# Prompt retention state: a DRAM scratch copy of one head's V operand, reloaded for an extra matmul in the next head

A Trainium2 kernel in Tile, reviewed for correctness before it was run.

## The reference

~~~python
import jax, jax.numpy as jnp
from jax import lax
import numpy as np
D_MODEL = 2048
BATCH = 1
SEQ = 256
DEPTH = 1
DEC_BATCH = 8
DEC_SEQ = 4
PAST_LEN = 2048
PAGE_SIZE = 128
N_RET_HEADS = 8
RET_DK = D_MODEL // N_RET_HEADS
RET_DV = 2 * RET_DK
D_RET_QK = N_RET_HEADS * RET_DK
D_RET_V = N_RET_HEADS * RET_DV
RET_CHUNK = 128
ROPE_BASE = 10000.0
D_CONV = D_MODEL
CONV_W = 3
D_FF = 5632
FFN_CONV_W = 3
EPS = 1e-6
D_IN = 2 * D_RET_QK + 2 * D_RET_V + 3 * D_CONV + 2 * D_MODEL
kernel_name = "retnet_shortconv_convffn_hybrid_step"
def rmsnorm(x, g):
    xf = x.astype(jnp.float32)
    y = xf * lax.rsqrt(jnp.mean(xf * xf, axis=-1, keepdims=True) + EPS)
    return (y * g.astype(jnp.float32)).astype(x.dtype)
def rotary(x, pos):
    half = x.shape[-1] // 2
    inv = ROPE_BASE ** (-jnp.arange(half, dtype=jnp.float32) / half)
    ang = pos.astype(jnp.float32)[:, None] * inv[None, :]
    cos = jnp.cos(ang)[None, :, None, :]
    sin = jnp.sin(ang)[None, :, None, :]
    xf = x.astype(jnp.float32)
    x1, x2 = xf[..., :half], xf[..., half:]
    return jnp.concatenate([x1 * cos - x2 * sin, x2 * cos + x1 * sin], axis=-1)
def causal_dwconv(u, buf, w):
    T = u.shape[1]
    width = w.shape[0]
    up = jnp.concatenate([buf.astype(u.dtype), u], axis=1)
    out = sum(w[i] * up[:, i:i + T] for i in range(width))
    return out, up[:, T:]
def retention_chunk(S, q, k, v, log_g):
    C = q.shape[2]
    i = jnp.arange(C, dtype=jnp.float32)
    diff = i[:, None] - i[None, :]
    causal = diff >= 0
    decay = jnp.where(causal[None], jnp.exp(log_g[:, None, None] * jnp.where(causal, diff, 0.0)[None]), 0.0)
    scores = jnp.einsum('bhid,bhjd->bhij', q, k) * decay[None]
    inner = jnp.einsum('bhij,bhje->bhie', scores, v)
    cross = jnp.einsum('bhid,bhde->bhie', q, S) * jnp.exp(log_g[:, None] * (i + 1.0))[None, :, :, None]
    k_dec = k * jnp.exp(log_g[:, None] * (C - 1.0 - i))[None, :, :, None]
    S_new = jnp.exp(log_g * C)[None, :, None, None] * S + jnp.einsum('bhjd,bhje->bhde', k_dec, v)
    return S_new, inner + cross
def retention(q, k, v, s0, chunk, log_g):
    B, H, T, _ = q.shape
    n = T // chunk
    def blocks(a):
        return jnp.moveaxis(a.reshape(B, H, n, chunk, a.shape[-1]), 2, 0)
    def step(S, qkv):
        return retention_chunk(S, qkv[0], qkv[1], qkv[2], log_g)
    s_new, o = lax.scan(step, s0, (blocks(q), blocks(k), blocks(v)))
    o = jnp.moveaxis(o, 0, 2).reshape(B, H, T, v.shape[-1])
    return o, s_new
def hybrid_layer(x, pos, s_ret, s_conv, s_ffn, chunk,
                 g_pre_mix, w_in, conv_w, p_ret, p_conv, w_o, g_post_mix,
                 g_pre_ffn, w_up, w_gate, ffn_conv_w, ffn_conv_b, w_down, g_post_ffn):
    B, T, _ = x.shape
    h = rmsnorm(x, g_pre_mix)
    z = h @ w_in
    cuts = np.cumsum([D_RET_QK, D_RET_QK, D_RET_V, D_RET_V, D_CONV, D_CONV, D_CONV, D_MODEL]).tolist()
    q, k, v, g_ret, gb, gc, hc, gate_a, gate_b = jnp.split(z, cuts, axis=-1)
    log_g = jnp.log1p(-jnp.exp2(-5.0 - jnp.arange(N_RET_HEADS, dtype=jnp.float32)))
    qr = rotary(q.reshape(B, T, N_RET_HEADS, RET_DK), pos)
    kr = rotary(k.reshape(B, T, N_RET_HEADS, RET_DK), pos) * (RET_DK ** -0.5)
    vh = v.reshape(B, T, N_RET_HEADS, RET_DV).astype(jnp.float32)
    o, s_ret_new = retention(qr.transpose(0, 2, 1, 3), kr.transpose(0, 2, 1, 3), vh.transpose(0, 2, 1, 3),
                             s_ret.astype(jnp.float32), chunk, log_g)
    o = o * lax.rsqrt(jnp.mean(o * o, axis=-1, keepdims=True) + EPS)
    o = o.transpose(0, 2, 1, 3).reshape(B, T, D_RET_V).astype(x.dtype)
    y_a = (jax.nn.silu(g_ret) * o) @ p_ret
    conv_out, s_conv_new = causal_dwconv(gc * hc, s_conv, conv_w)
    y_b = (gb * conv_out) @ p_conv
    m = jax.nn.sigmoid(gate_a) * y_a + jax.nn.sigmoid(gate_b) * y_b
    x = x + rmsnorm(m @ w_o, g_post_mix)
    h2 = rmsnorm(x, g_pre_ffn)
    u, s_ffn_new = causal_dwconv(h2 @ w_up, s_ffn, ffn_conv_w)
    f = (jax.nn.gelu(u + ffn_conv_b, approximate=True) * (h2 @ w_gate)) @ w_down
    x = x + rmsnorm(f, g_post_ffn)
    return x, s_ret_new.astype(s_ret.dtype), s_conv_new.astype(s_conv.dtype), s_ffn_new.astype(s_ffn.dtype)
def setup_inputs(seed: int = 0) -> dict:
    key = jax.random.key(seed)
    ks = jax.random.split(key, 20)
    f32 = jnp.float32
    def nrm(k, shape, scale):
        return jax.random.normal(k, shape, f32) * scale
    def gain(k, n):
        return 1.0 + 0.1 * jax.random.normal(k, (DEPTH, n), f32)
    return {
        "x_prompt": nrm(ks[0], (BATCH, SEQ, D_MODEL), 1.0),
        "x_sample": nrm(ks[1], (DEC_BATCH, DEC_SEQ, D_MODEL), 1.0),
        "state_ret": nrm(ks[2], (DEPTH, DEC_BATCH, N_RET_HEADS, RET_DK, RET_DV), 0.05),
        "state_conv": nrm(ks[3], (DEPTH, DEC_BATCH, CONV_W - 1, D_CONV), 1.0),
        "state_ffn": nrm(ks[4], (DEPTH, DEC_BATCH, FFN_CONV_W - 1, D_FF), 1.0),
        "g_pre_mix": gain(ks[5], D_MODEL),
        "w_in": nrm(ks[6], (DEPTH, D_MODEL, D_IN), D_MODEL ** -0.5),
        "conv_w": nrm(ks[7], (DEPTH, CONV_W, D_CONV), CONV_W ** -0.5),
        "p_ret": nrm(ks[8], (DEPTH, D_RET_V, D_MODEL), D_RET_V ** -0.5),
        "p_conv": nrm(ks[9], (DEPTH, D_CONV, D_MODEL), D_CONV ** -0.5),
        "w_o": nrm(ks[10], (DEPTH, D_MODEL, D_MODEL), D_MODEL ** -0.5),
        "g_post_mix": gain(ks[11], D_MODEL),
        "g_pre_ffn": gain(ks[12], D_MODEL),
        "w_up": nrm(ks[13], (DEPTH, D_MODEL, D_FF), D_MODEL ** -0.5),
        "w_gate": nrm(ks[14], (DEPTH, D_MODEL, D_FF), D_MODEL ** -0.5),
        "ffn_conv_w": nrm(ks[15], (DEPTH, FFN_CONV_W, D_FF), FFN_CONV_W ** -0.5),
        "ffn_conv_b": nrm(ks[16], (DEPTH, D_FF), 0.02),
        "w_down": nrm(ks[17], (DEPTH, D_FF, D_MODEL), D_FF ** -0.5),
        "g_post_ffn": gain(ks[18], D_MODEL),
    }
def reference(x_prompt, x_sample, state_ret, state_conv, state_ffn,
              g_pre_mix, w_in, conv_w, p_ret, p_conv, w_o, g_post_mix,
              g_pre_ffn, w_up, w_gate, ffn_conv_w, ffn_conv_b, w_down, g_post_ffn):
    pos_p = jnp.arange(SEQ, dtype=jnp.int32)
    pos_s = PAST_LEN + jnp.arange(DEC_SEQ, dtype=jnp.int32)
    yp, ys = x_prompt, x_sample
    rp, cp, fp, rs, cs, fs = [], [], [], [], [], []
    for l in range(DEPTH):
        w = (g_pre_mix[l], w_in[l], conv_w[l], p_ret[l], p_conv[l], w_o[l], g_post_mix[l],
             g_pre_ffn[l], w_up[l], w_gate[l], ffn_conv_w[l], ffn_conv_b[l], w_down[l], g_post_ffn[l])
        z_ret = jnp.zeros((BATCH, N_RET_HEADS, RET_DK, RET_DV), state_ret.dtype)
        z_conv = jnp.zeros((BATCH, CONV_W - 1, D_CONV), state_conv.dtype)
        z_ffn = jnp.zeros((BATCH, FFN_CONV_W - 1, D_FF), state_ffn.dtype)
        yp, a, b, c = hybrid_layer(yp, pos_p, z_ret, z_conv, z_ffn, RET_CHUNK, *w)
        ys, d, e, f = hybrid_layer(ys, pos_s, state_ret[l], state_conv[l], state_ffn[l], DEC_SEQ, *w)
        rp.append(a); cp.append(b); fp.append(c)
        rs.append(d); cs.append(e); fs.append(f)
    return (yp, ys, jnp.stack(rp), jnp.stack(cp), jnp.stack(fp), jnp.stack(rs), jnp.stack(cs), jnp.stack(fs))
_drawn_inputs = setup_inputs
def setup_inputs(seed=0):
    import zlib
    import numpy as np
    out = dict(_drawn_inputs(seed))
    spreads = {}
    factors = {'ffn_conv_b': 4.895}
    for name, (base, spread) in spreads.items():
        noise = np.random.default_rng([zlib.crc32(name.encode()), seed]).standard_normal(out[name].shape)
        drawn = base * np.exp(spread * noise) if base else spread * noise
        out[name] = __import__('jax').numpy.asarray(drawn.astype(out[name].dtype))
    for name, factor in factors.items():
        out[name] = (out[name] * factor).astype(out[name].dtype)
    return out
~~~

## The kernel before

This version passed the check below.

~~~python
import math
from contextlib import ExitStack
import numpy as np
import concourse.bass as bass
import concourse.tile as tile
from concourse import mybir
from concourse.masks import make_identity
from concourse._compat import with_exitstack
F32 = mybir.dt.float32
F32R = mybir.dt.float32r
AF = mybir.ActivationFunctionType
ALU = mybir.AluOpType
PSUM = bass.MemoryType.PSUM
P = 128
D_MODEL = 2048
SEQ = 256
DEC_B = 8
DEC_T = 4
PAST = 2048
NS = DEC_B * DEC_T
N = SEQ + NS
H = 8
DK = 256
DV = 512
D_FF = 5632
EPS = 1e-6
KT = D_MODEL // P
NF = D_FF // P
FH = NF // 2
NST = 5
J = 4
G2 = DEC_B // J
LAG = 2
PADW = 2 + SEQ + DEC_B * (DEC_T + 2)
CW = PADW - 2
LOG_G = np.log1p(-np.exp2(np.float32(-5.0) - np.arange(H, dtype=np.float32))).astype(np.float32)
def _exp32(x):
    return np.exp(x.astype(np.float64)).astype(np.float32)
G_STEP = _exp32(LOG_G * np.float32(DEC_T))
LINE = 128
class Pool:
    def __init__(self, pool):
        self.pool = pool
    def tile(self, shape, dtype, **kw):
        n = math.prod(shape[1:])
        each = LINE // 4
        if n % each == 0:
            return self.pool.tile(shape, dtype, **kw)
        t = self.pool.tile([shape[0], -(-n // each) * each], dtype, **kw)[:, :n]
        if len(shape) == 2:
            return t
        axes = " ".join(f"d{i}" for i in range(1, len(shape)))
        return t.rearrange(f"p ({axes}) -> p {axes}", **{f"d{i}": shape[i] for i in range(2, len(shape))})
@with_exitstack
def tile_hybrid_step(ctx: ExitStack, tc: tile.TileContext, a, o):
    nc = tc.nc
    V, S, G, T = nc.vector, nc.scalar, nc.gpsimd, nc.tensor
    cp = Pool(ctx.enter_context(tc.tile_pool(name="cp", bufs=1)))
    top = ctx.enter_context(tc.tile_pool(name="top", bufs=1, side="right"))
    top.tile([P, 24], F32, name="spare")
    wp = Pool(ctx.enter_context(tc.tile_pool(name="wp", bufs=3)))
    ps = ctx.enter_context(tc.tile_pool(name="ps", bufs=3, space=PSUM))
    def psum(tag, name):
        return ps.tile([P, 512], F32, tag=tag, name=name, bufs=3 if tag == "acc" else 5)
    def const(name, shape):
        t = cp.tile(shape, F32, name=name)
        nc.sync.dma_start(out=t, in_=a[name])
        return t
    n_unit = [0]
    def wunit(src, pieces, step=1024):
        u = n_unit[0]
        n_unit[0] += 1
        raw = wp.tile([P, 2048], F32, tag="raw", name=f"raw{u}")
        nc.sync.dma_start(out=raw[:, : sum(pieces)], in_=src)
        parts = []
        at = 0
        for i, n in enumerate(pieces):
            wh = wp.tile([P, 1024], F32R, tag="wh", name=f"wh{u}_{i}")
            wl = wp.tile([P, 1024], F32R, tag="wl", name=f"wl{u}_{i}")
            for c in range(0, n, step):
                to, of = slice(c, min(c + step, n)), slice(at + c, at + min(c + step, n))
                S.copy(wh[:, to], raw[:, of])
                V.tensor_tensor(out=wl[:, to], in0=raw[:, of], in1=wh[:, to].bitcast(F32), op=ALU.subtract)
            at += n
            parts += [(wh[:, c : c + P], wl[:, c : c + P]) for c in range(0, n, P)]
        return parts
    HALVES = (1024, 1024)
    def mm3(out, lh, ll, rh, rl, first, last):
        T.matmul(out, lh, rh, start=first, stop=False)
        T.matmul(out, lh, rl, start=False, stop=False)
        T.matmul(out, ll, rh, start=False, stop=last)
    def gemm(out, parts, ops):
        n = len(parts)
        for i, ((wh, wl), x) in enumerate(zip(parts, ops, strict=True)):
            mm3(out, wh, wl, x[:, 0, :], x[:, 1, :], i == 0, i == n - 1)
    def split(op, src, scale=None):
        if scale is None:
            S.copy(op[:, 0, :], src)
            V.tensor_tensor(out=op[:, 1, :], in0=src, in1=op[:, 0, :].bitcast(F32), op=ALU.subtract)
        else:
            S.mul(op[:, 0, :], src, scale)
            V.scalar_tensor_tensor(
                out=op[:, 1, :], in0=src, scalar=scale, in1=op[:, 0, :].bitcast(F32),
                op0=ALU.mult, op1=ALU.subtract,
            )
    def samp(t):
        return t.rearrange("p (b t) -> p b t", t=DEC_T)
    ident = cp.tile([P, P], F32, name="ident")
    make_identity(nc, ident)
    ones = cp.tile([P, P], F32, name="ones")
    V.memset(ones, 1.0)
    mhalf = cp.tile([P, 4], F32, name="mhalf")
    V.memset(mhalf, -0.5)
    def rstd_rows(sums, cols, rows, width, name):
        t = cp.tile([P, 4], F32, tag="rs", name=f"rs_{name}", bufs=4)
        r = cp.tile([P, 4], F32, tag="rr", name=f"rr_{name}", bufs=4)
        V.tensor_scalar(
            out=t[:rows, :cols], in0=sums, scalar1=1.0 / width, scalar2=EPS, op0=ALU.mult, op1=ALU.add
        )
        G.tensor_tensor(out=r[:rows, :cols], in0=t[:rows, :cols], in1=mhalf[:rows, :cols], op=ALU.pow)
        return r
    mean = cp.tile([P, 1], F32, name="mean")
    V.memset(mean, 1.0 / D_MODEL)
    LAST = N - P
    CHUNKS = ((0, 0, P, 0), (1, P, P, 0), (2, LAST, NS, P - NS))
    def rstd_tokens(sq, name):
        st = psum("r", f"st_{name}")
        for c, at, _, _ in CHUNKS:
            T.matmul(st[:, c : c + 1], sq[:, at : at + P], mean, start=True, stop=True)
        tt = cp.tile([P, 3], F32, tag="stt", name=f"stt_{name}", bufs=2)
        V.tensor_scalar(out=tt, in0=st[:, 0:3], scalar1=EPS, scalar2=None, op0=ALU.add)
        r = cp.tile([P, 3], F32, tag="str", name=f"str_{name}", bufs=2)
        G.tensor_tensor(out=r, in0=tt, in1=mhalf[:, 0:3], op=ALU.pow)
        return r
    def rstd_bcast(r, name):
        dg = cp.tile([P, N], F32, tag="stdg", name=f"stdg_{name}")
        rb = psum("r", f"strb_{name}")
        for c, _, n, skip in CHUNKS:
            to = slice(P * c, P * c + n)
            V.tensor_scalar(out=dg[:, to], in0=ident[:, skip:], scalar1=r[:, c : c + 1],
                            scalar2=None, op0=ALU.mult)
            T.matmul(rb[:, to], ones, dg[:, to], start=True, stop=True)
        return rb[:, :N]
    hstack = ExitStack()
    hp = Pool(hstack.enter_context(tc.tile_pool(name="hp", bufs=1)))
    hops = [hp.tile([P, 2, N], F32R, name=f"hop{k}") for k in range(KT)]
    acca = [hp.tile([P, N], F32, name=f"acca{k}") for k in range(KT)]
    rstd1 = hp.tile([P, N], F32, name="rstd1")
    warm = cp.tile([P, 4], F32, name="warm")
    S.activation(warm, mhalf, AF.Tanh)
    g1 = const("g1", [P, KT])
    pre = {}
    sq_acc = acca[0]
    with tc.tile_pool(name="xp", bufs=1) as xpool:
        xp = Pool(xpool)
        FIRST = (0, 1, 16)
        xt = xp.tile([P, KT, N], F32, name="xt")
        raws = [xp.tile([P, 2048], F32, name=f"raw_s{u}") for u in FIRST]
        whs = [xp.tile([P, 2048], F32R, name=f"wh_s{u}") for u in FIRST]
        wls = [xp.tile([P, 2048], F32R, name=f"wl_s{u}") for u in FIRST]
        accs = [psum("r" if i == 0 else "acc", f"a_s{u}") for i, u in enumerate(FIRST)]
        pieces = ((0, 2), (2, 4), (4, 8), (8, 12), (12, 16))
        for k0, k1 in pieces:
            nc.sync.dma_start(out=xt[:, k0:k1, :], in_=a["xT"][:, k0:k1, :])
            w = slice(P * k0, P * k1)
            for raw, u in zip(raws, FIRST, strict=True):
                nc.sync.dma_start(out=raw[:, w], in_=a["w_in"][u][:, w])
        for k0, k1 in pieces:
            w = slice(P * k0, P * k1)
            for k in range(k0, k1):
                S.activation(hops[k][:, 0, :], xt[:, k, :], AF.Copy, scale=g1[:, k : k + 1])
                V.scalar_tensor_tensor(
                    out=hops[k][:, 1, :], in0=xt[:, k, :], scalar=g1[:, k : k + 1],
                    in1=hops[k][:, 0, :].bitcast(F32), op0=ALU.mult, op1=ALU.subtract,
                )
            for i, raw in enumerate(raws):
                S.copy(whs[i][:, w], raw[:, w])
                V.tensor_tensor(out=wls[i][:, w], in0=raw[:, w], in1=whs[i][:, w].bitcast(F32),
                                op=ALU.subtract)
                for k in range(k0, k1):
                    c = slice(P * k, P * k + P)
                    mm3(accs[i][:, :N], whs[i][:, c], wls[i][:, c], hops[k][:, 0, :], hops[k][:, 1, :],
                        k == 0, k == KT - 1)
        for i, u in enumerate(FIRST):
            pre[u] = accs[i]
        for k0, k1 in pieces[1:]:
            if k0 == 2:
                k0 = 0
            sq = xp.tile([P, 4, N], F32, tag="sq", name=f"sq{k0}", bufs=1)
            S.square(sq, xt[:, k0:k1, :])
            for j in range(4):
                if k0 == 0 and j == 0:
                    G.tensor_copy(out=sq_acc, in_=sq[:, 0, :])
                else:
                    G.tensor_tensor(out=sq_acc, in0=sq_acc, in1=sq[:, j, :], op=ALU.add)
    def project(col, name):
        if col in pre:
            return pre.pop(col)
        parts = wunit(a["w_in"][col], HALVES)
        acc = psum("acc", name)
        gemm(acc[:, :N], parts, hops)
        return acc
    r1 = rstd_tokens(sq_acc, "n1")
    pre[17] = project(17, "a_s17")
    S.copy(rstd1, rstd_bcast(r1, "n1"))
    spstack = ExitStack()
    sp = Pool(spstack.enter_context(tc.tile_pool(name="sp", bufs=1, side="right")))
    astack = ExitStack()
    ap_ = Pool(astack.enter_context(tc.tile_pool(name="ap", bufs=1)))
    bmask = sp.tile([P, DEC_B], F32, name="bmask")
    nc.sync.dma_start(out=bmask, in_=a["bmask"])
    qpad = sp.tile([P, 2, G2, J, 32], F32, name="qpad")
    V.memset(qpad, 0.0)
    spad = sp.tile([P, P], F32R, name="spad")
    V.memset(spad.bitcast(F32), 0.0)
    def rows(t):
        return t.rearrange("p (j x) -> p j x", j=J)[:, :, : G2 * DEC_T].rearrange("p j (g t) -> p g j t", g=G2)
    def toks(t):
        return t.rearrange("p (g j t) -> p g j t", g=G2, j=J)
    sel = sp.tile([P, NS], F32, name="sel")
    V.tensor_copy(out=toks(sel), in_=rows(ident))
    cos = ap_.tile([P, N], F32, name="cos")
    sin = ap_.tile([P, N], F32, name="sin")
    nc.sync.dma_start(out=cos, in_=a["cos"])
    nc.sync.dma_start(out=sin, in_=a["sin"])
    kdec = ap_.tile([P, H, 3], F32, name="kdec")
    nc.sync.dma_start(out=kdec, in_=a["kdec"])
    qdec = ap_.tile([P, H, NS], F32, name="qdec")
    nc.sync.dma_start(out=qdec, in_=a["qdec"])
    V.tensor_tensor(out=cos, in0=cos, in1=rstd1, op=ALU.mult)
    V.tensor_tensor(out=sin, in0=sin, in1=rstd1, op=ALU.mult)
    class Head:
        pass
    def qk_unit(hd, s, j):
        h = hd.h
        if s == 0 and j == 0:
            hd.rot = ap_.tile([P, 4, N], F32, tag="rot", name=f"rot{h}")
        if j == 0:
            hd.raw = ap_.tile([P, 2, N], F32, tag="rt", name=f"qk{h}_{s}", bufs=3)
        raw = hd.raw
        acc = project((0, 16)[s] + 2 * h + j, f"a_qk{h}_{s}{j}")
        S.copy(raw[:, j, :], acc[:, :N])
        if j == 0:
            return
        tmp = ap_.tile([P, 2, N], F32, tag="rt", name=f"rt{h}_{s}", bufs=3)
        V.tensor_tensor(out=tmp[:, 0, :], in0=raw[:, 1, :], in1=sin, op=ALU.mult)
        V.tensor_tensor(out=tmp[:, 1, :], in0=raw[:, 0, :], in1=sin, op=ALU.mult)
        dst = hd.rot[:, 2 * s : 2 * s + 2, :]
        V.tensor_tensor(out=dst, in0=raw, in1=cos.unsqueeze(1).to_broadcast([P, 2, N]), op=ALU.mult)
        V.tensor_tensor(out=dst[:, 0, :], in0=dst[:, 0, :], in1=tmp[:, 0, :], op=ALU.subtract)
        V.tensor_tensor(out=dst[:, 1, :], in0=dst[:, 1, :], in1=tmp[:, 1, :], op=ALU.add)
    def qk_split(hd):
        h, rot = hd.h, hd.rot
        hd.qkh = ap_.tile([P, 4, SEQ], F32R, tag="ph", name=f"qkh{h}")
        hd.qkl = ap_.tile([P, 4, SEQ], F32R, tag="pl", name=f"qkl{h}")
        S.copy(hd.qkh, rot[:, :, :SEQ])
        V.tensor_tensor(out=hd.qkl, in0=rot[:, :, :SEQ], in1=hd.qkh.bitcast(F32), op=ALU.subtract)
        hd.krep = ap_.tile([P, 2, 4, NS], F32, tag="krep", name=f"krep{h}")
        S.copy(hd.krep, rot[:, 2:4, SEQ:].unsqueeze(2).to_broadcast([P, 2, 4, NS]))
    def v_unit(hd, e):
        if e == 0:
            hd.vT = ap_.tile([P, 4, SEQ + 4 * NS], F32, tag="vT", name=f"vT{hd.h}")
        acc = project(32 + 4 * hd.h + e, f"a_v{hd.h}_{e}")
        V.tensor_tensor(out=hd.vT[:, e, :SEQ], in0=acc[:, :SEQ], in1=rstd1[:, :SEQ], op=ALU.mult)
        V.tensor_tensor(
            out=hd.vT[:, e, SEQ:].rearrange("p (r n) -> p r n", r=4),
            in0=acc[:, SEQ:N].unsqueeze(1).to_broadcast([P, 4, NS]),
            in1=rstd1[:, SEQ:N].unsqueeze(1).to_broadcast([P, 4, NS]), op=ALU.mult,
        )
    def g_unit(hd, e):
        h = hd.h
        acc = project(64 + 4 * h + e, f"a_g{h}_{e}")
        gr = ap_.tile([P, N], F32, tag="gr", name=f"gr{h}_{e}")
        V.tensor_tensor(out=gr, in0=acc[:, :N], in1=rstd1, op=ALU.mult)
        th = ap_.tile([P, N], F32, tag="th", name=f"th{h}_{e}")
        S.activation(th, gr, AF.Tanh, scale=0.5)
        sge = sp.tile([P, N], F32, tag="sg", name=f"sg{h}_{e}", bufs=4)
        V.scalar_tensor_tensor(out=sge, in0=th, scalar=1.0, in1=gr, op0=ALU.add, op1=ALU.mult)
        hd.sg.append(sge)
    def scores(hd):
        h, qkh, qkl, rot = hd.h, hd.qkh, hd.qkl, hd.rot
        mask = ap_.tile([P, N], F32, tag="mask", name=f"mask{h}")
        nc.sync.dma_start(out=mask, in_=a["mask"][h])
        sc0 = psum("r", f"sc0_{h}")
        for dt in range(2):
            mm3(sc0[:, :SEQ], qkh[:, 2 + dt, :P], qkl[:, 2 + dt, :P], qkh[:, dt, :], qkl[:, dt, :],
                dt == 0, dt == 1)
        sc1 = psum("r", f"sc1_{h}")
        for dt in range(2):
            mm3(sc1[:, :P], qkh[:, 2 + dt, P:], qkl[:, 2 + dt, P:], qkh[:, dt, P:], qkl[:, dt, P:],
                dt == 0, dt == 1)
        scs = psum("r", f"scs_{h}")
        for dt in range(2):
            T.matmul(scs[:, :NS], hd.krep[:, dt].rearrange("p r n -> p (r n)"), rot[:, dt, SEQ:],
                     start=dt == 0, stop=dt == 1)
        sm = ap_.tile([P, 3 * P], F32, tag="sm", name=f"sm{h}")
        V.tensor_tensor(out=sm[:, :SEQ], in0=sc0[:, :SEQ], in1=mask[:, :SEQ], op=ALU.mult)
        V.tensor_tensor(out=sm[:, SEQ:], in0=sc1[:, :P], in1=mask[:, :P], op=ALU.mult)
        sms = ap_.tile([P, NS], F32, tag="sms", name=f"sms{h}")
        V.tensor_tensor(out=sms, in0=scs[:, :NS], in1=mask[:, SEQ:], op=ALU.mult)
        hd.smh = ap_.tile([P, 3 * P], F32R, tag="smh", name=f"smh{h}")
        hd.sml = ap_.tile([P, 3 * P], F32R, tag="sml", name=f"sml{h}")
        S.copy(hd.smh, sm)
        V.tensor_tensor(out=hd.sml, in0=sm, in1=hd.smh.bitcast(F32), op=ALU.subtract)
        S.copy(rows(spad), toks(sms))
        for q in (1, 3):
            r = slice(32 * q, 32 * q + 32)
            V.tensor_tensor(out=rows(spad)[r], in0=toks(sms)[r], in1=rows(spad)[r].bitcast(F32),
                            op=ALU.subtract)
    def q_pad(hd):
        h, rot = hd.h, hd.rot
        for g in range(G2):
            at = J * DEC_T * g
            V.tensor_tensor(
                out=qpad[:, :, g, :, DEC_T * g : DEC_T * g + DEC_T],
                in0=rot[:, 0:2, SEQ + at : SEQ + at + J * DEC_T].rearrange("p d (j t) -> p d j t", j=J),
                in1=qdec[:, h, at : at + J * DEC_T].rearrange("p (j t) -> p j t", j=J)
                .unsqueeze(1).to_broadcast([P, 2, J, DEC_T]), op=ALU.mult,
            )
    def v_trans(hd):
        h = hd.h
        hd.vh = ap_.tile([P, 2, DV], F32R, tag="ph", name=f"vh{h}")
        hd.vl = ap_.tile([P, 2, DV], F32R, tag="pl", name=f"vl{h}")
        hd.vs = sp.tile([P, DV], F32R, tag="vs", name=f"vs{h}")
        for c in range(3):
            tp = psum("r", f"tv{h}_{c}")
            for e in range(4):
                T.transpose(tp[:, P * e : P * e + P], hd.vT[:, e, P * c : P * c + P], ident)
            if c < 2:
                S.copy(hd.vh[:, c, :], tp)
                V.tensor_tensor(out=hd.vl[:, c, :], in0=tp, in1=hd.vh[:, c, :].bitcast(F32),
                                op=ALU.subtract)
            else:
                S.copy(hd.vs, tp)
                V.tensor_tensor(out=hd.vs[64:, :], in0=tp[64:, :], in1=hd.vs[64:, :].bitcast(F32),
                                op=ALU.subtract)
    def k_trans(hd):
        h = hd.h
        hd.kh = ap_.tile([P, 2, DK], F32R, tag="kh", name=f"kh{h}")
        hd.kl = ap_.tile([P, 2, DK], F32R, tag="kl", name=f"kl{h}")
        hd.ks = sp.tile([P, DK], F32R, tag="ks", name=f"ks{h}")
        for c in range(3):
            tp = psum("r", f"tk{h}_{c}")
            for dt in range(2):
                src = hd.rot[:, 2 + dt, P * c : P * c + P] if c < 2 else hd.krep[:, dt].rearrange("p r n -> p (r n)")
                T.transpose(tp[:, P * dt : P * dt + P], src, ident)
            dec = kdec[:, h, c : c + 1]
            if c < 2:
                S.activation(hd.kh[:, c, :], tp[:, :DK], AF.Copy, scale=dec)
                V.scalar_tensor_tensor(out=hd.kl[:, c, :], in0=tp[:, :DK], scalar=dec,
                                       in1=hd.kh[:, c, :].bitcast(F32), op0=ALU.mult, op1=ALU.subtract)
            else:
                S.activation(hd.ks, tp[:, :DK], AF.Copy, scale=dec)
                for q in (1, 3):
                    r = slice(32 * q, 32 * q + 32)
                    V.scalar_tensor_tensor(out=hd.ks[r, :], in0=tp[r, :DK], scalar=dec[r],
                                           in1=hd.ks[r, :].bitcast(F32), op0=ALU.mult, op1=ALU.subtract)
    def prompt_out(hd):
        h = hd.h
        hd.ss = sp.tile([P, 4], F32, tag="ss", name=f"ss{h}", bufs=2)
        pos = []
        for c in range(2):
            po = psum("r", f"o{h}_{c}")
            for j in range(c + 1):
                col = P * c if j == 0 else SEQ
                mm3(po, hd.smh[:, col : col + P], hd.sml[:, col : col + P], hd.vh[:, j, :], hd.vl[:, j, :],
                    j == 0, j == c)
            ot = sp.tile([P, DV], F32, tag="on", name=f"on{h}_{c}", bufs=2)
            S.activation(ot, po, AF.Square, accum_out=hd.ss[:, c : c + 1])
            pos.append((po, ot))
        rr = rstd_rows(hd.ss[:, 0:2], 2, P, DV, f"p{h}")
        for c, (po, ot) in enumerate(pos):
            S.activation(ot, po, AF.Copy, scale=rr[:, c : c + 1])
            hd.on.append(ot)
    def prompt_state(hd):
        h = hd.h
        for dt in range(2):
            pst = psum("r", f"pst{h}_{dt}")
            for c in range(2):
                mm3(pst, hd.kh[:, c, P * dt : P * dt + P], hd.kl[:, c, P * dt : P * dt + P],
                    hd.vh[:, c, :], hd.vl[:, c, :], c == 0, c == 1)
            so = ap_.tile([P, DV], F32, tag="so", name=f"so{h}_{dt}", bufs=2)
            S.copy(so, pst)
            nc.sync.dma_start(out=o["ret_p"][h, P * dt : P * dt + P, :], in_=so)
    def state_load(hd, b):
        st = sp.tile([P, 2, DV], F32, tag="st", name=f"st{hd.h}_{b}", bufs=NST)
        nc.sync.dma_start(out=st, in_=a["state"][hd.h, b])
        hd.st[b] = st
    def state_cross(hd, g):
        if g == 0:
            hd.pso = psum("r", f"pso{hd.h}")
        for dt in range(2):
            for j in range(J):
                T.matmul(hd.pso[32 * j : 32 * j + 32, :], qpad[:, dt, g, j, :], hd.st[J * g + j][:, dt, :],
                         start=g == 0 and dt == 0, stop=g == G2 - 1 and dt == 1)
        if g == 0:
            T.matmul(hd.pso, spad, hd.vs, start=False, stop=False)
    def state_update(hd, b):
        h, st = hd.h, hd.st[b]
        kb = sp.tile([P, DK], F32R, tag="kb", name=f"kb{h}_{b}", bufs=2)
        S.activation(kb, hd.ks.bitcast(F32), AF.Copy, scale=bmask[:, b : b + 1])
        for dt in range(2):
            pu = psum("r", f"pu{h}_{b}{dt}")
            T.matmul(pu, kb[:, P * dt : P * dt + P], hd.vs, start=True, stop=True)
            V.scalar_tensor_tensor(out=st[:, dt, :], in0=st[:, dt, :], scalar=float(G_STEP[h]),
                                   in1=pu, op0=ALU.mult, op1=ALU.add)
        nc.sync.dma_start(out=o["ret_s"][h, b], in_=st)
    def state_batch(hd, b):
        if b == 0:
            for j in range(J):
                state_load(hd, j)
        if b % J == 0:
            state_cross(hd, b // J)
        state_update(hd, b)
        if b + J < DEC_B:
            state_load(hd, b + J)
    def sample_out(hd):
        h = hd.h
        os_ = sp.tile([P, DV], F32, tag="os", name=f"os{h}")
        S.activation(os_, hd.pso, AF.Square, accum_out=hd.ss[:, 2:3])
        rs = rstd_rows(hd.ss[:, 2:3], 1, P, DV, f"s{h}")
        S.activation(os_, hd.pso, AF.Copy, scale=rs[:, 0:1])
        hd.os = os_
    def gated(hd):
        h = hd.h
        for e in range(4):
            tp = psum("r", f"to{h}_{e}")
            for c in range(2):
                T.transpose(tp[:, P * c : P * c + P], hd.on[c][:, P * e : P * e + P], ident)
            T.matmul(tp[:, SEQ:N], hd.os[:, P * e : P * e + P], sel, start=True, stop=True)
            y = sp.tile([P, N], F32, tag="y", name=f"y{h}_{e}", bufs=2)
            V.tensor_tensor(out=y, in0=tp[:, :N], in1=hd.sg[e], op=ALU.mult)
            op = sp.tile([P, 2, N], F32R, tag="yop", name=f"yop{h}_{e}", bufs=4)
            split(op, y, 0.5)
            hd.yops.append(op)
    def p_ret_unit(hd, g):
        h = hd.h
        parts = wunit(a["p_ret"][h, g], HALVES)
        for j in range(4):
            n = 4 * g + j
            acc = psum("acc", f"a_p{h}_{n}")
            gemm(acc[:, :N], parts[4 * j : 4 * j + 4], hd.yops)
            if h == 0:
                S.copy(acca[n], acc[:, :N])
            else:
                V.tensor_tensor(out=acca[n], in0=acc[:, :N], in1=acca[n], op=ALU.add)
    def tail(hd):
        for b in range(DEC_B):
            yield lambda b=b: state_batch(hd, b)
        yield lambda: sample_out(hd)
        yield lambda: gated(hd)
        for g in range(4):
            yield lambda g=g: p_ret_unit(hd, g)
    def run(steps, n):
        for _ in range(n):
            f = next(steps, None)
            if f is not None:
                f()
    rest = iter(())
    for h in range(H):
        hd = Head()
        hd.h, hd.sg, hd.on, hd.yops, hd.st = h, [], [], [], {}
        for i, (s, j) in enumerate(((0, 0), (0, 1), (1, 0), (1, 1))):
            qk_unit(hd, s, j)
            run(rest, 1)
        qk_split(hd)
        for e, n in enumerate((1, 2, 1, 1)):
            v_unit(hd, e)
            run(rest, n)
        scores(hd)
        run(rest, 1)
        q_pad(hd)
        g_unit(hd, 0)
        k_trans(hd)
        g_unit(hd, 1)
        v_trans(hd)
        run(rest, 1)
        prompt_out(hd)
        g_unit(hd, 2)
        run(rest, 1)
        prompt_state(hd)
        g_unit(hd, 3)
        run(rest, 2)
        rest = tail(hd)
    astack.close()
    bstack = ExitStack()
    bp = Pool(bstack.enter_context(tc.tile_pool(name="bp", bufs=1)))
    convw = bp.tile([P, 3, KT], F32, name="convw")
    nc.sync.dma_start(out=convw, in_=a["convw"])
    sconv = bp.tile([P, KT, DEC_B, 2], F32, name="sconv")
    nc.sync.dma_start(out=sconv, in_=a["sconv"])
    convo = bp.tile([P, KT, 18], F32, name="convo")
    rsq = bp.tile([P, N], F32, name="rsq")
    V.tensor_tensor(out=rsq, in0=rstd1, in1=rstd1, op=ALU.mult)
    NPAD = 3
    pads = [bp.tile([P, PADW], F32, name=f"bpad{i}") for i in range(NPAD)]
    for t in pads:
        V.memset(t[:, 0:2], 0.0)
    def pad_views(t):
        return t[:, 2 : 2 + SEQ], t[:, 2 + SEQ :].rearrange("p (b t) -> p b t", t=DEC_T + 2)
    def conv_views(t):
        return t[:, :SEQ], t[:, SEQ + 2 : SEQ + 2 + DEC_B * (DEC_T + 2) - 2]
    def dwconv(t, w, k, pool, name, bias=None):
        c = pool.tile([P, PADW], F32, tag="cv", name=name, bufs=2)
        if bias is None:
            V.tensor_scalar(out=c[:, :CW], in0=t[:, :CW], scalar1=w[:, 0, k : k + 1], scalar2=None,
                            op0=ALU.mult)
        else:
            V.tensor_scalar(out=c[:, :CW], in0=t[:, :CW], scalar1=w[:, 0, k : k + 1], scalar2=bias,
                            op0=ALU.mult, op1=ALU.add)
        for i in (1, 2):
            V.scalar_tensor_tensor(out=c[:, :CW], in0=t[:, i : i + CW], scalar=w[:, i, k : k + 1],
                                   in1=c[:, :CW], op0=ALU.mult, op1=ALU.add)
        return c
    def csamp(c):
        return c[:, 2 + SEQ :].rearrange("p (b t) -> p b t", t=DEC_T + 2)[:, :, :DEC_T]
    bops = []
    for k in range(KT):
        if k == KT // 2:
            run(rest, 16)
            spstack.close()
            mstack = ExitStack()
            mp = Pool(mstack.enter_context(tc.tile_pool(name="mp", bufs=1, side="right")))
            bp2 = Pool(bstack.enter_context(tc.tile_pool(name="bp2", bufs=1)))
        acc = project(112 + k, f"a_c{k}")
        cs = bp.tile([P, N], F32, tag="cs", name=f"cs{k}", bufs=2)
        V.tensor_tensor(out=cs, in0=acc[:, :N], in1=rsq, op=ALU.mult)
        run(rest, 1)
        acc = project(128 + k, f"a_h{k}")
        t = pads[k % NPAD]
        tpr, tsa = pad_views(t)
        G.tensor_copy(out=tsa[:, :, 0:2], in_=sconv[:, k])
        V.tensor_tensor(out=tpr, in0=acc[:, :SEQ], in1=cs[:, :SEQ], op=ALU.mult)
        V.tensor_tensor(out=tsa[:, :, 2:], in0=samp(acc[:, SEQ:N]), in1=samp(cs[:, SEQ:]), op=ALU.mult)
        G.tensor_copy(out=convo[:, k, 0:2], in_=tpr[:, SEQ - 2 :])
        G.tensor_copy(out=convo[:, k, 2:].rearrange("p (b t) -> p b t", t=2), in_=tsa[:, :, DEC_T:])
        c = dwconv(t, convw, k, bp, f"bc{k}")
        run(rest, 1)
        acc = project(96 + k, f"a_b{k}")
        bs = bp.tile([P, N], F32, tag="bs", name=f"bs{k}", bufs=2)
        V.tensor_tensor(out=bs, in0=acc[:, :N], in1=rstd1, op=ALU.mult)
        V.tensor_tensor(out=bs[:, :SEQ], in0=bs[:, :SEQ], in1=c[:, :SEQ], op=ALU.mult)
        V.tensor_tensor(out=samp(bs[:, SEQ:]), in0=samp(bs[:, SEQ:]), in1=csamp(c), op=ALU.mult)
        op = (bp if k < KT // 2 else bp2).tile([P, 2, N], F32R, name=f"bop{k}")
        split(op, bs)
        bops.append(op)
        run(rest, 1)
    nc.sync.dma_start(out=o["conv"], in_=convo)
    mops = []
    for n in range(KT):
        parts = []
        for s, col in enumerate((144, 160)):
            acc = project(col + n, f"a_gt{n}_{s}")
            gr = bp2.tile([P, N], F32, tag="gr2", name=f"gr2_{n}_{s}", bufs=2)
            V.tensor_tensor(out=gr, in0=acc[:, :N], in1=rstd1, op=ALU.mult)
            th = bp2.tile([P, N], F32, tag="th2", name=f"th2_{n}_{s}", bufs=3)
            S.activation(th, gr, AF.Tanh, scale=0.5)
            parts.append(th)
        V.scalar_tensor_tensor(out=acca[n], in0=parts[0], scalar=1.0, in1=acca[n], op0=ALU.add, op1=ALU.mult)
        pw = wunit(a["p_conv"][n], HALVES)
        acc = psum("acc", f"a_yb{n}")
        gemm(acc[:, :N], pw, bops)
        mb = bp2.tile([P, N], F32, tag="mb", name=f"mb{n}", bufs=2)
        V.scalar_tensor_tensor(out=mb, in0=parts[1], scalar=1.0, in1=acc[:, :N], op0=ALU.add, op1=ALU.mult)
        V.tensor_tensor(out=mb, in0=mb, in1=acca[n], op=ALU.add)
        op = mp.tile([P, 2, N], F32R, name=f"mop{n}")
        split(op, mb, 0.5)
        mops.append(op)
    bstack.close()
    hstack.close()
    xp1 = Pool(ctx.enter_context(tc.tile_pool(name="x1p", bufs=1)))
    x1 = xp1.tile([P, KT, N], F32, name="x1")
    for q in range(4):
        nc.sync.dma_start(out=x1[:, 4 * q : 4 * q + 4, :], in_=a["xT"][:, 4 * q : 4 * q + 4, :])
    g2 = const("g2", [P, KT])
    g3 = const("g3", [P, KT])
    g4 = const("g4", [P, KT])
    hops2 = [xp1.tile([P, 2, N], F32R, name=f"h2op{k}") for k in range(KT)]
    rb3 = xp1.tile([P, N], F32, name="rb3")
    cstack = ExitStack()
    ccp = Pool(cstack.enter_context(tc.tile_pool(name="ccp", bufs=1)))
    mix = [ccp.tile([P, N], F32, name=f"mix{n}") for n in range(KT)]
    sqm = ccp.tile([P, N], F32, name="sqm")
    def square_into(total, src, pool, n, name):
        if n == 0:
            S.square(total, src)
        else:
            sq = pool.tile([P, N], F32, tag="sqt", name=name, bufs=3)
            S.square(sq, src)
            V.tensor_tensor(out=total, in0=total, in1=sq, op=ALU.add)
    def mixed(n, acc):
        square_into(sqm, acc[:, :N], ccp, n, f"sqm{n}")
        S.activation(mix[n], acc[:, :N], AF.Copy, scale=g2[:, n : n + 1])
    for n in range(KT):
        parts = wunit(a["w_o"][n], HALVES)
        acc = psum("acc", f"a_o{n}")
        gemm(acc[:, :N], parts, mops)
        if n < KT - 1:
            mixed(n, acc)
    firsts = (("up", 0), ("gate", 0), ("up", 1))
    pre2 = {}
    parts_s = []
    for i, (w, f) in enumerate(firsts):
        src = a["w_" + w][f]
        if i == 2:
            parts_s.append(wunit(src, HALVES, 512))
            continue
        raw = wp.tile([P, 2048], F32, tag="raw", name=f"raw_d{i}")
        nc.sync.dma_start(out=raw, in_=src)
        wh = ccp.tile([P, 2048], F32R, name=f"wh_d{i}")
        wl = ccp.tile([P, 2048], F32R, name=f"wl_d{i}")
        for at in range(0, 2048, 512):
            w = slice(at, at + 512)
            S.copy(wh[:, w], raw[:, w])
            V.tensor_tensor(out=wl[:, w], in0=raw[:, w], in1=wh[:, w].bitcast(F32), op=ALU.subtract)
        parts_s.append([(wh[:, P * k : P * k + P], wl[:, P * k : P * k + P]) for k in range(KT)])
    for i, key in enumerate(firsts):
        pre2[key] = psum("r" if i < 2 else "acc", f"a_d{i}")
    sq1 = ccp.tile([P, N], F32, name="sq1")
    def residual(k):
        V.tensor_tensor(out=mix[k], in0=mix[k], in1=rb2, op=ALU.mult)
        (V if k < 2 else G).tensor_tensor(out=x1[:, k, :], in0=x1[:, k, :], in1=mix[k], op=ALU.add)
    def mixer_input(k):
        S.activation(hops2[k][:, 0, :], x1[:, k, :], AF.Copy, scale=g3[:, k : k + 1])
        V.scalar_tensor_tensor(
            out=hops2[k][:, 1, :], in0=x1[:, k, :], scalar=g3[:, k : k + 1],
            in1=hops2[k][:, 0, :].bitcast(F32), op0=ALU.mult, op1=ALU.subtract,
        )
        for i, key in enumerate(firsts):
            mm3(pre2[key][:, :N], *parts_s[i][k], hops2[k][:, 0, :], hops2[k][:, 1, :], k == 0, k == KT - 1)
    with tc.manual_schedule(engines={mybir.EngineType.DVE, mybir.EngineType.Activation, mybir.EngineType.Pool}):
        mixed(KT - 1, acc)
        rb2 = rstd_bcast(rstd_tokens(sqm, "n2"), "n2")
        for k in range(KT + LAG):
            if k < KT:
                residual(k)
            if k == 3 * KT // 4:
                parts_g = wunit(a["w_gate"][1], HALVES)
            if k >= LAG:
                mixer_input(k - LAG)
                square_into(sq1, x1[:, k - LAG, :], ccp, k - LAG, f"sq1_{k - LAG}")
    def product(w, f, tag="acc", parts=None):
        if (w, f) in pre2:
            return pre2.pop((w, f))
        parts = parts or wunit(a["w_" + w][f], HALVES)
        acc = psum(tag, f"a_{w}{f}")
        gemm(acc[:, :N], parts, hops2)
        return acc
    pre2["gate", 1] = product("gate", 1, "r", parts_g)
    r3 = rstd_tokens(sq1, "n3")
    pre2["up", 2] = product("up", 2)
    S.copy(rb3, rstd_bcast(r3, "n3"))
    cstack.close()
    mstack.close()
    dp = Pool(ctx.enter_context(tc.tile_pool(name="dp", bufs=1)))
    fw = dp.tile([P, 3, NF], F32, name="fw")
    nc.sync.dma_start(out=fw, in_=a["fw"])
    fb = dp.tile([P, NF], F32, name="fb")
    nc.sync.dma_start(out=fb, in_=a["fb"])
    sffn = dp.tile([P, NF, DEC_B, 2], F32, name="sffn")
    nc.sync.dma_start(out=sffn, in_=a["sffn"])
    ffno = dp.tile([P, NF, 18], F32, name="ffno")
    accs_d = dp.tile([P, KT, N], F32, name="accd")
    accd = [accs_d[:, n, :] for n in range(KT)]
    sqd = dp.tile([P, N], F32, name="sqd")
    pads2 = [dp.tile([P, PADW], F32, name=f"dpad{i}") for i in range(NPAD)]
    for t in pads2:
        V.memset(t[:, 0:2], 0.0)
    C1 = math.sqrt(0.044715)
    C2 = math.sqrt(2.0 / math.pi)
    for half in range(2):
        fops = []
        for j in range(FH):
            f = FH * half + j
            acc = product("up", f)
            t = pads2[f % NPAD]
            tpr, tsa = pad_views(t)
            G.tensor_copy(out=tsa[:, :, 0:2], in_=sffn[:, f])
            V.tensor_tensor(out=tpr, in0=acc[:, :SEQ], in1=rb3[:, :SEQ], op=ALU.mult)
            V.tensor_tensor(out=tsa[:, :, 2:], in0=samp(acc[:, SEQ:N]), in1=samp(rb3[:, SEQ:]), op=ALU.mult)
            G.tensor_copy(out=ffno[:, f, 0:2], in_=tpr[:, SEQ - 2 :])
            G.tensor_copy(out=ffno[:, f, 2:].rearrange("p (b t) -> p b t", t=2), in_=tsa[:, :, DEC_T:])
            c = dwconv(t, fw, f, dp, f"fc{f}", bias=fb[:, f : f + 1])
            u = dp.tile([P, PADW], F32, tag="u", name=f"u{f}", bufs=2)
            S.activation(u[:, :CW], c[:, :CW], AF.Square, scale=C1)
            V.scalar_tensor_tensor(out=u[:, :CW], in0=u[:, :CW], scalar=1.0, in1=c[:, :CW],
                                   op0=ALU.add, op1=ALU.mult)
            S.activation(u[:, :CW], u[:, :CW], AF.Tanh, scale=C2)
            V.scalar_tensor_tensor(out=u[:, :CW], in0=u[:, :CW], scalar=1.0, in1=c[:, :CW],
                                   op0=ALU.add, op1=ALU.mult)
            acc = product("gate", f)
            gt = dp.tile([P, N], F32, tag="gt", name=f"gt{f}", bufs=2)
            V.tensor_tensor(out=gt, in0=acc[:, :N], in1=rb3, op=ALU.mult)
            V.tensor_tensor(out=gt[:, :SEQ], in0=gt[:, :SEQ], in1=u[:, :SEQ], op=ALU.mult)
            V.tensor_tensor(out=samp(gt[:, SEQ:]), in0=samp(gt[:, SEQ:]), in1=csamp(u), op=ALU.mult)
            op = dp.tile([P, 2, N], F32R, tag="fop", name=f"fop{f}", bufs=FH + 3)
            split(op, gt, 0.5)
            fops.append(op)
        for n in range(KT):
            parts = []
            for q in range(2):
                parts += wunit(a["w_down"][half, n, q], (768, 640))
            acc = psum("acc", f"a_d{half}_{n}")
            gemm(acc[:, :N], parts, fops)
            if half == 0:
                S.copy(accd[n], acc[:, :N])
            else:
                V.tensor_tensor(out=accd[n], in0=acc[:, :N], in1=accd[n], op=ALU.add)
                square_into(sqd, accd[n], dp, n, f"sqd{n}")
                S.activation(accd[n], accd[n], AF.Copy, scale=g4[:, n : n + 1])
        if half == 0:
            nc.sync.dma_start(out=o["ffn"][:, :FH, :], in_=ffno[:, :FH, :])
        else:
            nc.sync.dma_start(out=o["ffn"][:, FH:, :], in_=ffno[:, FH:, :])
    rb4 = rstd_bcast(rstd_tokens(sqd, "n4"), "n4").unsqueeze(1).to_broadcast([P, 2, N])
    for k in range(0, KT, 4):
        pairs = (slice(k, k + 2), slice(k + 2, k + 4))
        for to in pairs:
            V.tensor_tensor(out=accs_d[:, to, :], in0=accs_d[:, to, :], in1=rb4, op=ALU.mult)
        to = pairs[1]
        V.tensor_tensor(out=x1[:, to, :], in0=x1[:, to, :], in1=accs_d[:, to, :], op=ALU.add)
        for j in (k, k + 1):
            G.tensor_tensor(out=x1[:, j, :], in0=x1[:, j, :], in1=accd[j], op=ALU.add)
        for to in pairs:
            nc.sync.dma_start(out=o["y"][:, to, :], in_=x1[:, to, :])
def _constants():
    half = DK // 2
    inv = (10000.0 ** (-np.arange(half) / half)).astype(np.float32)
    pos = np.concatenate([np.arange(SEQ), np.tile(PAST + np.arange(DEC_T), DEC_B)]).astype(np.float32)
    ang = (inv[:, None] * pos[None, :]).astype(np.float32).astype(np.float64)
    scale = np.float32(DK ** -0.5)
    mask = np.zeros((H, P, N), np.float32)
    kdec = np.zeros((P, H, 3), np.float32)
    qdec = np.zeros((P, H, NS), np.float32)
    i = np.arange(SEQ, dtype=np.float32)
    t = np.arange(NS) % DEC_T
    b = np.arange(NS) // DEC_T
    row = np.arange(P) % NS
    for h in range(H):
        d = i[None, :] - i[:P, None]
        mask[h, :, :SEQ] = np.where(d >= 0, _exp32(LOG_G[h] * np.where(d >= 0, d, 0).astype(np.float32)), 0) * scale
        ds = (t[None, :] - t[row][:, None]).astype(np.float32)
        ok = (ds >= 0) & (b[None, :] == b[row][:, None])
        mask[h, :, SEQ:] = np.where(ok, _exp32(LOG_G[h] * np.where(ok, ds, 0).astype(np.float32)), 0) * scale
        dec = _exp32(LOG_G[h] * (np.float32(SEQ - 1) - i)) * scale
        kdec[:, h, 0] = dec[:P]
        kdec[:, h, 1] = dec[P:]
        kdec[:, h, 2] = _exp32(LOG_G[h] * (DEC_T - 1 - t[row]).astype(np.float32)) * scale
        qdec[:, h, :] = _exp32(LOG_G[h] * (t + 1).astype(np.float32))[None, :]
    bmask = (b[row][:, None] == np.arange(DEC_B)[None, :]).astype(np.float32)
    return {
        "cos": np.cos(ang).astype(np.float32), "sin": np.sin(ang).astype(np.float32),
        "mask": mask, "kdec": kdec, "qdec": qdec, "bmask": bmask,
    }
def _units(w, kt):
    k, n = w.shape
    return np.ascontiguousarray(
        w.reshape(k // (kt * P), kt, P, n // P, P).transpose(0, 3, 2, 1, 4)
    ).reshape(k // (kt * P), n // P, P, kt * P)
def _cols(v):
    return np.ascontiguousarray(v.reshape(-1, P).T)
_OUTS = {
    "y": (P, KT, N), "ret_p": (H, DK, DV), "ret_s": (H, DEC_B, P, 2, DV),
    "conv": (P, KT, 18), "ffn": (P, NF, 18),
}
def kernel(**inputs):
    import concourse.bacc as _bacc
    from concourse.bass_utils import run_bass_kernel_spmd as _run
    g = {k: np.asarray(v) for k, v in inputs.items()}
    x = np.concatenate([g["x_prompt"].reshape(SEQ, D_MODEL), g["x_sample"].reshape(NS, D_MODEL)])
    arr = _constants()
    arr["xT"] = np.ascontiguousarray(x.T.reshape(KT, P, N).transpose(1, 0, 2))
    arr["w_in"] = _units(g["w_in"][0], KT)[0]
    arr["p_ret"] = np.ascontiguousarray(
        g["p_ret"][0].reshape(H, 4, P, 4, 4, P).transpose(0, 3, 2, 4, 1, 5)
    ).reshape(H, 4, P, 2048)
    arr["p_conv"] = _units(g["p_conv"][0], KT)[0]
    arr["w_o"] = _units(g["w_o"][0], KT)[0]
    arr["w_up"] = _units(g["w_up"][0], KT)[0]
    arr["w_gate"] = _units(g["w_gate"][0], KT)[0]
    wd = _units(g["w_down"][0], FH // 2)
    arr["w_down"] = np.ascontiguousarray(wd.reshape(2, 2, KT, P, FH // 2 * P).transpose(0, 2, 1, 3, 4))
    arr["state"] = np.ascontiguousarray(
        g["state_ret"][0].reshape(DEC_B, H, 2, P, DV).transpose(1, 0, 3, 2, 4)
    )
    arr["sconv"] = np.ascontiguousarray(
        g["state_conv"][0].reshape(DEC_B, 2, KT, P).transpose(3, 2, 0, 1)
    )
    arr["sffn"] = np.ascontiguousarray(
        g["state_ffn"][0].reshape(DEC_B, 2, NF, P).transpose(3, 2, 0, 1)
    )
    arr["convw"] = np.ascontiguousarray(g["conv_w"][0].reshape(3, KT, P).transpose(2, 0, 1))
    arr["fw"] = np.ascontiguousarray(g["ffn_conv_w"][0].reshape(3, NF, P).transpose(2, 0, 1))
    arr["fb"] = _cols(g["ffn_conv_b"][0])
    for name, src in (("g1", "g_pre_mix"), ("g2", "g_post_mix"), ("g3", "g_pre_ffn"), ("g4", "g_post_ffn")):
        arr[name] = _cols(g[src][0])
    nc = _bacc.Bacc("TRN2", target_bir_lowering=False, num_devices=1)
    a = {
        k: nc.dram_tensor(f"in_{k}", v.shape, mybir.dt.from_np(v.dtype), kind="ExternalInput").ap()
        for k, v in arr.items()
    }
    o = {k: nc.dram_tensor(f"out_{k}", s, F32, kind="ExternalOutput").ap() for k, s in _OUTS.items()}
    with tile.TileContext(nc, schedule_with_timeline_sim=True) as tc:
        tile_hybrid_step(tc, a, o)
    r = _run(nc, [{f"in_{k}": v for k, v in arr.items()}], core_ids=[0]).results[0]
    r = {k: np.asarray(r[f"out_{k}"]) for k in _OUTS}
    y = r["y"].transpose(2, 1, 0).reshape(N, D_MODEL)
    def tails(t, width):
        t = t.transpose(2, 1, 0).reshape(18, width)
        return (
            np.ascontiguousarray(t[:2]).reshape(1, 1, 2, width),
            np.ascontiguousarray(t[2:]).reshape(1, DEC_B, 2, width),
        )
    conv_p, conv_s = tails(r["conv"], D_MODEL)
    ffn_p, ffn_s = tails(r["ffn"], D_FF)
    ret_p = r["ret_p"].reshape(1, 1, H, DK, DV)
    ret_s = np.ascontiguousarray(r["ret_s"].transpose(1, 0, 3, 2, 4)).reshape(1, DEC_B, H, DK, DV)
    return (
        np.ascontiguousarray(y[:SEQ]).reshape(1, SEQ, D_MODEL),
        np.ascontiguousarray(y[SEQ:]).reshape(DEC_B, DEC_T, D_MODEL),
        ret_p, conv_p, ffn_p, ret_s, conv_s, ffn_s,
    )
~~~

## The change

During head 6, the high part of the transposed prompt V, `hd.vh`, is saved to a DRAM scratch tile. During the second half of head 7's prompt state, it is brought back through the gpsimd queue into a float32r tile of the existing "ph" tag. It then serves as the stationary operand of one more matmul against head 7's V. Reusing the tag means the staging tile takes no additional SBUF.

~~~diff
--- before.py
+++ after.py
@@ -228,8 +228,9 @@
     qdec = ap_.tile([P, H, NS], F32, name="qdec")
     nc.sync.dma_start(out=qdec, in_=a["qdec"])
     V.tensor_tensor(out=cos, in0=cos, in1=rstd1, op=ALU.mult)
     V.tensor_tensor(out=sin, in0=sin, in1=rstd1, op=ALU.mult)
+    scr = []
     class Head:
         pass
     def qk_unit(hd, s, j):
         h = hd.h
@@ -373,13 +374,20 @@
             S.activation(ot, po, AF.Copy, scale=rr[:, c : c + 1])
             hd.on.append(ot)
     def prompt_state(hd):
         h = hd.h
+        if h == 6:
+            scr.append(tc.dram_tile([P, 2, DV], F32, name=f"scr{h}"))
+            nc.sync.dma_start(out=scr[0], in_=hd.vh.bitcast(F32))
         for dt in range(2):
             pst = psum("r", f"pst{h}_{dt}")
             for c in range(2):
                 mm3(pst, hd.kh[:, c, P * dt : P * dt + P], hd.kl[:, c, P * dt : P * dt + P],
                     hd.vh[:, c, :], hd.vl[:, c, :], c == 0, c == 1)
+            if h == 7 and dt == 1:
+                tv = ap_.tile([P, 2, DV], F32R, tag="ph", name=f"vxx{h}")
+                nc.gpsimd.dma_start(out=tv, in_=scr[0])
+                T.matmul(pst, tv[:, 0, :P], hd.vh[:, 0, :], start=True, stop=True)
             so = ap_.tile([P, DV], F32, tag="so", name=f"so{h}_{dt}", bufs=2)
             S.copy(so, pst)
             nc.sync.dma_start(out=o["ret_p"][h, P * dt : P * dt + P, :], in_=so)
     def state_load(hd, b):
~~~

## The check

The check is the build for the chip, then a run in the instruction-level simulator with its race detector on. The run must end, and the outputs must be finite and agree with the reference within bounds. The ways it can end:

A. it passes
B. a data race: two accesses to the same memory (SBUF, PSUM or DRAM) that nothing orders, a PSUM bank conflict among them
C. a semaphore race: a wait that different increments can meet, or an increment or clear that is not ordered with a wait and can change what the wait sees
D. deadlock or hang: instructions wait on each other for ever, whether the build finds the cycle, the simulator stops, or the run times out
E. NaN or inf turns up in an output or on the way
F. wrong values: finite, but they differ from the reference by more than the check allows
G. a read of memory that was never written or still holds another tile's data, or an access out of bounds
H. the build refuses the kernel: no space, an operand or instruction that the hardware rules do not allow, or a check of the builder such as low-precision accumulation
I. the chip stops the program with an error

## The review, before the run

**Slots of tag "ph" (the place that deserves the least trust).** `ap_` is opened with `bufs=1`, and no user of "ph" overrides that. The wrapper's `Pool.tile` passes the request straight through, because 2·512 = 1024 elements is a multiple of 32. So the tag has one slot of 4 KiB per partition.

Its tiles are first written in this order: `qkh0`, `vh0`, `qkh1`, `vh1`, …, `qkh7`, `vh7`, and now `vxx7`. Before the change each tile was finished before the next needed the slot. `qkh` is last read in `scores`, before `v_trans` writes `vh`. `vh` is last read in `prompt_state`, before the next head's `qk_split`.

The new tile breaks this pattern:
- `nc.gpsimd.dma_start(out=tv, in_=scr[0])` is the first write of `tv`, so it needs the slot that `vh7` holds.
- `vh7` is released only after all its accessors. The last one is the new `T.matmul(pst, tv[:, 0, :P], hd.vh[:, 0, :], start=True, stop=True)`.
- That matmul reads `tv`, so it must follow the DMA.

The cycle is DMA → release of `vh7` → matmul → DMA. Reordering cannot help, because one instruction needs both tiles live and the tag has one slot. The matmul is traced for h = 7, dt = 1, and the head loop reaches it. The scheduler therefore runs out of progress when the kernel is built.

**Work behind the cycle.** `S.copy(so, pst)` for dt = 1 and the `ret_p` DMA depend on the blocked matmul. Closing `ap_` also needs `tv` and `vh7` released, so phase B space cannot be freed either. Nothing later breaks the cycle.

**DRAM scratch.** At h = 6, `scr` receives one [128, 2, 512] fp32 tile, 512 KiB. It is written by the sync queue and read by the gpsimd queue a head later. It is a tile, so the read is ordered after the write. `qkh7` must also wait for that outgoing DMA before taking over `vh6`'s slot. That wait is satisfiable, because the DMA depends only on `vh6`. The list is filled at h = 6 before `scr[0]` is used at h = 7, so there is no index error.

**Dtypes and issuing engine.** `hd.vh.bitcast(F32)` makes the outgoing DMA a plain fp32 copy. The return goes from fp32 to float32r and counts as a cast. The Trainium skill (DMA: Bandwidth & Descriptors) allows a cast only from GpSimd, which is the queue used. Shapes agree at [128, 2, 512]. The matmul is float32r on both sides, K = 128, M = 128, N = 512, which fits one bank.

**PSUM.** `pst` uses tag "r" with five buffers, beside three for "acc", eight banks in all. The new group starts after the `mm3` group in the same bank has stopped, all on TensorE, and `S.copy` follows it. This adds no bank conflict.

**Semaphores.** The change adds no manual semaphore, and no manual-schedule block covers it.

**Uninitialised reads.** `v_trans` writes both chunks of `vh6`, so the scratch is fully written. No NaN source appears.

**Values, if it could run.** `start=True` replaces the finished sum. `ret_p[7, 128:256, :]` would become a product of head 6's V with head 7's V over the first 128 tokens. With V near unit variance, its entries would be about √128 ≈ 11. The true state carries a k scaled by 1/16 and decayed, so its entries are about 1 or less. That would clearly fail the comparison, but only after a completed run.

**Remaining doubt.** `tc.dram_tile` is not used elsewhere in the kernel. If it, or the float32r DMA destination, were rejected, the build would refuse the kernel before scheduling.

Chances: A 1%, B 1%, C 1%, D 88%, E 0%, F 4%, G 2%, H 3%, I 0%.

Forecast: D

## The result

The version deadlocked.

~~~text
DeadlockException: Deadlock detected!
Tile vxx7_10017 (needed by I-10018, InstDMACopy from kernel.py::388) is waiting for a slot of tag 'ph' of pool 'ap' (bufs=1); all of that tag's slots are held by vh7_9757.
Tile raw128_10785 (needed by I-10786, InstDMACopy from kernel.py::74) is waiting for a slot of tag 'raw' of pool 'wp' (bufs=3); all of that tag's slots are held by raw125_10555, raw126_10640, raw127_10715.
Tile a_c1_10493 (needed by I-10494, InstMatmult from kernel.py::89) is waiting for a slot of tag 'acc' of pool 'ps' (bufs=3); all of that tag's slots are held by a_b0_10416, a_c0_10247, a_h0_10337.
Tile wh125_1_10561 (needed by I-10563, InstTensorCopy from kernel.py::82) is waiting for a slot of tag 'wh' of pool 'wp' (bufs=3); all of that tag's slots are held by wh124_0_10485, wh124_1_10489, wh125_0_10557.
If the tiles on a line above must be live at the same time, raise bufs= for their tag or give some of them another tag.
  line 811, in kernel: with tile.TileContext(nc, schedule_with_timeline_sim=True) as tc:
~~~

## Why

**Code order.** All of this is head 7.
- `v_trans` writes `vh7`, allocated with `tag="ph"`. `prompt_out` then reads it, and so do the `mm3` calls of `prompt_state` for dt = 0 and dt = 1.
- After the last `mm3` call of dt = 1 comes the added write of `vxx7`, `nc.gpsimd.dma_start(out=tv, in_=scr[0])`.
- After that write comes the added `T.matmul(pst, tv[:, 0, :P], hd.vh[:, 0, :], start=True, stop=True)`, which reads both tiles.

So `vh7` is the earlier tile and `vxx7` the later, but the last reader of `vh7` stands after the first write of `vxx7`.

**The cycle.** `ap_` is opened with `bufs=1`, so tag "ph" has one slot.
- The DMA into `vxx7` waits for that slot.
- `vh7` gives it up only after its last accessor, the added matmul.
- The matmul reads what the DMA writes.

The tool's first `Tile` line states the wait and the holder: `vxx7_10017` is "waiting for a slot of tag 'ph' of pool 'ap' (bufs=1)", held by `vh7_9757`. It does not name the accessor that keeps `vh7` alive. The code leaves only the added matmul, since every other reader of `vh7` comes before the DMA.

**The other three lines.** They follow from the first. Counting `wunit` calls:
- `project(17, "a_s17")` is unit 0.
- Head 0 finds all four q and k columns in `pre` and uses units 1 to 8.
- Each of heads 1 to 7 uses 12 units of its own and 4 of the previous head's `p_ret`, up to unit 120.
- In the loop with `bops`, k = 0 takes 121 to 123, k = 1 takes 124 to 126, and k = 2 takes 127 to 129. The tail steps run by then are state batches and `sample_out`, which load no weights.

Hence `wh124` feeds `a_c1`, `wh125` feeds `a_h1`, and `raw128` is for `a_h2`. `a_c1` needs an "acc" bank, and all three hold the k = 0 results `a_c0`, `a_h0` and `a_b0`. Their readers write tiles of `bp`, opened after `astack.close()`. That `bp` lacks space because `ap` is not yet released fits the code, but no line of the message says so. The "raw" and "wh" queues then fill behind `a_c1`. Raising `bufs` on those three tags would not break the cycle.

**Repair.** None is shown. The smallest is to drop the added `T.matmul` line (not run). The last reader of `vh7` is then the last dt = 1 `mm3` call, before the DMA, so the slot comes free. `pst` also keeps the real state. Removing the whole addition gives back the version that passed.

Changing only the tag of `tv` to "pl" should also break the cycle without more space (not run). `vl7`, which holds that slot, has its last reader in the same `mm3`. A second "ph" buffer would break it too, if 4 KiB more per partition fit, which is not shown. Neither cures the result: with `start=True` the matmul replaces the finished sum, so half of head 7's `ret_p` should come out wrong (not run).

The save at `h == 6` and the `scr` list are no part of the cycle. Whether that DRAM tile and the cast on reload would pass simulation is not settled.

## On a chip

No program reached a chip or the simulator, because the exception came at the exit of `TileContext`, when slots are assigned. The fault is a slot allocation that cannot be satisfied, so there is nothing to do harm on a chip; this rests on the tool message and the code.

## The review in hindsight

The review was right in letter and cause. The deciding step was to compare where `vh7` is last read with where the new tile of the same tag is first written: "DMA → release of `vh7` → matmul → DMA". It also established that no user of "ph" overrides `bufs=1`, and that the h = 7, dt = 1 branch is reached. The tool's first `Tile` line names the same tile, tag and holder.

The remark that phase B space cannot be freed agrees with the secondary lines: by the unit count they belong to the first trips of the `bops` loop, and the k = 0 accumulators are still held. The review did not list those queues, which was not needed for the verdict. Its forecast about wrong values was not tested, since the build stopped first.

## What to carry to other kernels

When a change adds a tile to an existing tag, list that tag's tiles by first write and compare the new tile's first write with the last reader of the tile that holds the slot. If one instruction reads both tiles and the tag has one slot, the build deadlocks whatever the schedule. In a deadlock report with several lines, look for the tile whose own last reader needs the waiter; full queues elsewhere may only be backed up behind it.
